# A change to a kernel

A Trainium2 kernel in raw Bass. Each change is traced through the code before it is run; then its result is given, and at the end why.

## The inputs

From the reference program:

~~~python
D_MODEL = 1024
BATCH = 1
SEQ = 512
DEPTH = 1
DEC_BATCH = 1
DEC_SEQ = 512
PAST_LEN = 128
HEAD_DIM = 64
MIX_WIDTH = D_MODEL
A_WIDTH = MIX_WIDTH // 2
B_WIDTH = MIX_WIDTH - A_WIDTH
A_HEADS = A_WIDTH // HEAD_DIM
A_KV_HEADS = A_HEADS // 4
A_GROUP = A_HEADS // A_KV_HEADS
B_HEADS = B_WIDTH // HEAD_DIM
Q_BLOCK = 128
GRID_W = 64
WIN_ROWS = 8
WIN_COLS = 16
ROPE_THETA = 10000.0
ROPE_AXIS_DIM = HEAD_DIM // 2
D_FF = 4 * D_MODEL
EPS = 1e-6
IN_COLS = A_WIDTH + 2 * A_KV_HEADS * HEAD_DIM + 3 * B_WIDTH
kernel_name = "hybrid_gqa_axialrope_natten_encoder"
_drawn_inputs = setup_inputs
def setup_inputs(seed: int = 0) -> dict:
    key = jax.random.key(seed)
    ks = jax.random.split(key, 16)
    f32 = jnp.float32
    def gain(k, shape):
        return (1.0 + 0.02 * jax.random.normal(k, shape)).astype(f32)
    def weight(k, shape, fan_in):
        return (jax.random.normal(k, shape) * fan_in ** -0.5).astype(f32)
    return {
        "x_prompt": jax.random.normal(ks[0], (BATCH, SEQ, D_MODEL), f32),
        "x_sample": jax.random.normal(ks[1], (DEC_BATCH, DEC_SEQ, D_MODEL), f32),
        "norm_attn_g": gain(ks[2], (DEPTH, D_MODEL)),
        "w_in": weight(ks[3], (DEPTH, D_MODEL, IN_COLS), D_MODEL),
        "q_norm_g": gain(ks[4], (DEPTH, HEAD_DIM)),
        "k_norm_g": gain(ks[5], (DEPTH, HEAD_DIM)),
        "nat_rel_bias": (0.1 * jax.random.normal(ks[6], (DEPTH, B_HEADS, 2 * WIN_ROWS - 1, 2 * WIN_COLS - 1))).astype(f32),
        "out_norm_a_g": gain(ks[7], (DEPTH, A_WIDTH)),
        "out_norm_b_g": gain(ks[8], (DEPTH, B_WIDTH)),
        "w_out": weight(ks[9], (DEPTH, MIX_WIDTH, D_MODEL), MIX_WIDTH),
        "norm_mlp_g": gain(ks[10], (DEPTH, D_MODEL)),
        "w_up": weight(ks[11], (DEPTH, D_MODEL, D_FF), D_MODEL),
        "w_down": weight(ks[12], (DEPTH, D_FF, D_MODEL), D_FF),
        "final_norm_g": gain(ks[13], (D_MODEL,)),
    }
def setup_inputs(seed=0):
    import zlib
    import numpy as np
    out = dict(_drawn_inputs(seed))
    spreads = {}
    factors = {'q_norm_g': 5.538,
     'k_norm_g': 4.674,
     'out_norm_a_g': 5.317,
     'out_norm_b_g': 5.513,
     'norm_mlp_g': 3.856,
     'final_norm_g': 2.729}
    for name, (base, spread) in spreads.items():
        noise = np.random.default_rng([zlib.crc32(name.encode()), seed]).standard_normal(out[name].shape)
        drawn = base * np.exp(spread * noise) if base else spread * noise
        out[name] = __import__('jax').numpy.asarray(drawn.astype(out[name].dtype))
    for name, factor in factors.items():
        out[name] = (out[name] * factor).astype(out[name].dtype)
    return out
~~~

## The kernel

This version passes the check below. Parts that the changes do not touch are left out, as marked.

~~~python
from contextlib import ExitStack
import numpy as np
import concourse.bass as bass
from concourse import mybir
F32 = mybir.dt.float32
F32R = mybir.dt.float32r
ALU = mybir.AluOpType
ACT = mybir.ActivationFunctionType
AX_X = mybir.AxisListType.X
P = 128
D = 1024
SEQ = 512
NB = 2
TOK = NB * SEQ
NT = TOK // P
TPB = NT // NB
DT = D // P
HD = 64
AH, KVH, BH = 8, 2, 8
# ... lines 20 to 28 left out
KB0, VB0 = QB0 + BH * HD, QB0 + 2 * BH * HD
# ... lines 30 to 32 left out
TMW = TVB + BH // 2 * A_VW
# ... lines 34 to 47 left out
NA, NBS = NB * AH * TPB, NB * BH * TPB
A_ORDER = [0, 4, 1, 5, 2, 6, 3, 7]
A_HEADS = [(b, h) for b in range(NB) for h in A_ORDER]
B_HEADS = [(b, h) for b in range(NB) for h in range(BH)]
PAIRS = NB * AH // 2
PAIR_SLOTS = 3
HD_SLOTS = 3
STK_SLOTS = 3
# ... lines 56 to 73 left out
def a_out_bank(head):
    return OB_BANK if head == NB * AH - 1 else OA_BANK
# ... lines 76 to 85 left out
def b_at(s, lag=0):
    return s - lag if 0 <= s - lag < NBS else None
# ... lines 88 to 99 left out
FM_BANKS = [4 * b + j for j in range(4) for b in range(NB)]
# ... lines 101 to 109 left out
] + [
    Block("out", "w_out", half * PC, PC, (b,), [(4 * (2 * b + half) + j) % OUT_BANKS for j in range(4)],
          {(0, 0): (1, 1), (1, 0): (2, 0)}.get((b, half)), 3 if b == 0 else 1)
    for b in range(NB) for half in range(2)
# ... lines 114 to 120 left out
PIECE_DOWN = PIECE_UP + NB * DT
# ... lines 122 to 148 left out
UP_BANK = {0: 4, 1: 6, 3: 0, 2: 4, 4: 4, 5: 0, 6: 4}
UP_FRESH = (0, 1, 3)
ROLES = {0: "11", 1: "21", 2: "11", 3: "sum", 4: "12", 5: "22", 6: "21"}
SUMS = {3: 0, 4: 2, 2: 4, 6: 6}
def down_base(c):
    return PIECE_DOWN + 2 * PER_DOWN * c
def up_base(c):
    return down_base(c) - PER_DOWN
def down_piece(c, v, kt):
    return down_base(c) + 2 * place(c, v) + kt
def seven_piece(c, v, kt):
    return up_base(c) + 2 * UP_AT[v] + kt
def seven_done(c, v, j):
    return 2 * VERS * (c - SEVEN) + 2 * UP_AT[v] + j + 1
def copy_no(c, v, j):
    return 6 * (c - SEVEN) + 2 * {0: 0, 3: 1, 2: 2}[v] + j
def phase_of(c, up):
    return 2 * c - 1 if up else 2 * c
def piece_of(c, up, v, kt):
    return seven_piece(c, v, kt) if up else down_piece(c, v, kt)
def sum_no(ph, v, kt):
    return 6 * ph + 2 * (ph // 2) + SUMS[v] + kt
def add_no(c, v, t):
    if c == NCHUNK - 1 and v in (4, 6):
        return TPB * (VERS * c + 5) + LAST_TAIL.index((v, t))
    return TPB * (VERS * c + place(c, v)) + t
def sum_added(c, v, t):
    return TPB * (VERS * c + 5) + t if c == NCHUNK - 1 and v == 4 else add_no(c, v, t)
def bank_added(c, bank):
    return add_no(c, 6 if bank < 4 else 5, bank % 4) + 1
def full_down(c, v, t):
    return add_no(c, v, t) + 1
FULL_BEFORE = [sum(len(x.banks) - 1 for x in BLOCKS[:i]) for i in range(len(BLOCKS) + 1)]
FULL_DOWN = FULL_BEFORE[-1]
NORM_BANKS = {(1, 0): [0, 1, 2, 3], (1, 1): [6, 7],
              (2, 0): [6, 7], (2, 1): [4, 5, 6, 7]}
HSUM_AT = 3 * DT + 4 + 1
def shape_constants():
    t = np.arange(SEQ)
    col, row = t // GH, t % GH
    half = HD // 4
    freqs = (10000.0 ** (-np.arange(half, dtype=np.float32) / np.float32(half))).astype(np.float32)
    cos = np.zeros((SEQ, 2, 2, half), np.float32)
    sin = np.zeros((SEQ, 2, 2, half), np.float32)
    for axis, pos in enumerate((row, col)):
        ang = (pos.astype(np.float32)[:, None] * freqs[None, :]).astype(np.float32)
        cos[:, axis, 0] = cos[:, axis, 1] = np.cos(ang.astype(np.float64))
        sin[:, axis, 0] = -np.sin(ang.astype(np.float64))
        sin[:, axis, 1] = np.sin(ang.astype(np.float64))
    rope = np.stack([cos.reshape(TPB, P, HD), sin.reshape(TPB, P, HD)], 0)
    rope = np.ascontiguousarray(rope.transpose(2, 0, 1, 3)).reshape(P, 2 * TPB * HD)
    mask = np.full((P, 3, NZ, GH), MASKED, np.float32)
    b = np.arange(P) // GH
    for v, tile in enumerate((0, 1, TPB - 1)):
        qc = tile * COLS_PER_TILE + b
        cs = np.clip(qc - WC // 2, 0, GW - WC)
        for z in range(NZ):
            kc = tile * COLS_PER_TILE - WC // 2 + z
            mask[(kc >= cs) & (kc < cs + WC), v, z, :] = 0.0
    return rope, mask.reshape(P, 3 * NZ * GH), np.eye(P, dtype=np.float32)
def encoder_program(nc, xs_in, xTs_in, w_in, bias_tab, w_gains, norm_mlp_gain, final_gain, qk_gains, w_out, w_up, w_down,
                    rope_c, mask_c, ident_c, ys_out, rstd_line):
    with ExitStack() as ctx:
        def sb(name, shape, dt=F32, where=ctx):
            return where.enter_context(nc.sbuf_tensor(name, shape, dt))
        def sem(name):
            return ctx.enter_context(nc.semaphore(name))
        ident = sb("ident", [P, P])
        space = ExitStack()
        turn1_0 = sb("turn1_0", [P, PC], F32, space)
        space.close()
        turnB = sb("turnB", [P, PTB_SLOTS, KW])
        space = ExitStack()
        turn0 = sb("turn0", [P, 2, PC], F32, space)
        space.close()
        k_lo1_1 = sb("k_lo1_1", [P, KVH, SEQ], F32R)
        w_gain = sb("w_gain", [P, 2, DT])
        stat = sb("stat", [P, 4, NT, 2])
        half_ms = sb("half_ms", [P, NT])
        rms = sb("rms", [P, 4, NT, 2])
# ... lines 229 to 235 stand in the diff
        space.close()
        space = ExitStack()
        s4_hi = sb("s4_hi", [P, 4, SEQ], F32R, space)
        space.close()
        w_raw = sb("w_raw", [P, RAW_SLOTS, PC])
        w_hi = sb("w_hi", [P, W_SLOTS, PC], F32R)
        w_lo = sb("w_lo", [P, W_SLOTS, PC], F32R)
        w_pad = sb("w_pad", [P, 32])
        space = ExitStack()
        sqf = sb("sqf", [P, 4, 2, SEQ], F32, space)
        raw11 = sb("raw11", [P, 2, PC], F32, space)
        raw22 = sb("raw22", [P, 2, PC], F32, space)
        space.close()
        biasm = sb("biasm", [P, 3, BH, KW])
        space = ExitStack()
        turn1_1 = sb("turn1_1", [P, PC], F32, space)
        turn2 = sb("turn2", [P, 2, PC], F32, space)
        s2_hi = sb("s2_hi", [P, 4, SEQ], F32R, space)
        s2_lo = sb("s2_lo", [P, 4, SEQ], F32R, space)
        uv_hi = sb("uv_hi", [P, UV_SLOTS, 2, SEQ], F32R, space)
        uv_lo = sb("uv_lo", [P, UV_SLOTS, 2, SEQ], F32R, space)
        s3_hi = sb("s3_hi", [P, 4, SEQ], F32R, space)
        s3_lo = sb("s3_lo", [P, 4, SEQ], F32R, space)
        s4_lo = sb("s4_lo", [P, 4, SEQ], F32R, space)
        space.close()
        space = ExitStack()
        below_sums = sb("below_sums", [P, 3 * PC + 4 * SEQ], F32, space)
        s2_sum = sb("s2_sum", [P, 4, SEQ], F32, space)
        above_s2 = sb("above_s2", [P, 4 * SEQ], F32, space)
        h12 = sb("h12", [P, 4, SEQ], F32, space)
        above_h12 = sb("above_h12", [P, 4 * SEQ], F32, space)
        s1_sum = sb("s1_sum", [P, 4, SEQ], F32, space)
        s3_sum = sb("s3_sum", [P, 4, SEQ], F32, space)
        s4_sum = sb("s4_sum", [P, 4, SEQ], F32, space)
        space.close()
        space = ExitStack()
        below_gain = sb("below_gain", [P, 3 * PC], F32, space)
        out_gain = sb("out_gain", [P, D], F32, space)
        space.close()
        space = ExitStack()
        sB = sb("sB", [P, SB_SLOTS, KW], F32, space)
        probB = sb("probB", [P, PROB_SLOTS, KW], F32, space)
        space.close()
        rope = sb("rope", [P, 2, TPB, HD])
        tab = sb("tab", [P, 4, TPB, HD])
        space = ExitStack()
        rt = sb("rt", [P, 3, QKW], F32, space)
        space.close()
        space = ExitStack()
        stg = sb("stg", [P, 4, SEQ], F32R, space)
        space.close()
        xn = sb("xn", [P, 2, D])
        pj = sb("pj", [P, NT, TMW])
        qkg = sb("qkg", [P, 4, HD])
        hss = sb("hss", [P, NT, AH + KVH])
        negmax = sb("negmax", [P, 2, NA])
        pinv = sb("pinv", [P, NB * (AH + BH), TPB])
# ... lines 293 to 298 stand in the diff
        mask = sb("mask", [P, 3, NZ * GH], F32, space)
        bias_raw = sb("bias_raw", [P, BH, GH * NZ], F32, space)
        space.close()
        space = ExitStack()
        qkb_1 = sb("qkb_1", [P, 2 * BH * HD // P, SEQ], F32, space)
        qkb_0 = sb("qkb_0", [P, 2 * BH * HD // P, SEQ], F32, space)
        space.close()
        space = ExitStack()
        xr_low = sb("xr_low", [P, TPB, D], F32, space)
        turnA_1 = sb("turnA_1", [P, PTA_SLOTS, SEQ], F32, space)
        space.close()
        xr = sb("xr", [P, NT, D])
        space = ExitStack()
        turnA_0 = sb("turnA_0", [P, PTA_SLOTS, SEQ], F32, space)
        vsh_0 = sb("vsh_0", [P, 3, BH // 2 * A_VW], F32, space)
        sqj = sb("sqj", [P, TPB, PC], F32, space)
        sqj_pad = sb("sqj_pad", [P, 2 * DT * SEQ - PTA_SLOTS * SEQ - 3 * (BH // 2) * A_VW - TPB * PC], F32, space)
        k_hh_0 = sb("k_hh_0", [P, KVH, SEQ], F32R, space)
        k_lo1_0 = sb("k_lo1_0", [P, KVH, SEQ], F32R, space)
        q_hl = sb("q_hl", [P, PAIR_SLOTS, 2, SEQ], F32R, space)
        q_hd = sb("q_hd", [P, HD_SLOTS, SEQ], F32R, space)
        stk0 = sb("stk0", [P, 3, SEQ], F32R, space)
        space.close()
        space = ExitStack()
        yo = sb("yo", [P, NT, D], F32, space)
        junk = sb("junk", [P, NT, 2, PC], F32, space)
        space.close()
        hT = [sb(f"hT_{b}", [P, 2, DT, SEQ], F32R) for b in range(NB)]
        turnA, vsh, qkb = (turnA_0, turnA_1), (vsh_0, vsh_1), (qkb_0, qkb_1)
        k_hh, k_lo1 = (k_hh_0, k_hh_1), (k_lo1_0, k_lo1_1)
        ps = [ctx.enter_context(nc.psum_tensor(f"ps{i}", [P, PC], F32)) for i in range(8)]
        xg_ready = sem("xg_ready")
        half_ready = sem("half_ready")
        prep_turned = sem("prep_turned")
        prep_hi = sem("prep_hi")
        prep_lo = sem("prep_lo")
        k_landed = [sem(f"k_landed{b}") for b in range(NB)]
        hd_landed = [sem(f"hd_landed{n}") for n in range(HD_SLOTS)]
        ones_ready = sem("ones_ready")
        line_landed = sem("line_landed")
        row_landed = sem("row_landed")
        stg_ready = sem("stg_ready")
        stk_landed = [sem(f"stk_landed{n}") for n in range(STK_SLOTS)]
        x_left = [sem(f"x_left{t}") for t in range(NT)]
        x_right = [sem(f"x_right{t}") for t in range(NT)]
        w_landed = [sem(f"w_landed{s}") for s in range(RAW_SLOTS)]
        const_landed = sem("const_landed")
        all_ones = sem("all_ones")
        xT_landed = [sem(f"xT_landed{k}") for k in range(DT)]
        pool_landed = sem("pool_landed")
        gain_landed = sem("gain_landed")
        mlp_gain_landed = sem("mlp_gain_landed")
        h_copied = sem("h_copied")
        h_summed = sem("h_summed")
        hs_hi = sem("hs_hi")
        hs_lo = sem("hs_lo")
        seven_full = sem("seven_full")
        blocks_made = sem("blocks_made")
        banks_copied = sem("banks_copied")
        t4_done = sem("t4_done")
        vsh_rest = sem("vsh_rest")
        vsh_landed = [sem(f"vsh_landed{b}") for b in range(NB)]
        xr_landed = [sem(f"xr_landed{b}") for b in range(NB)]
        y_stored = sem("y_stored")
        yrms_ready = sem("yrms_ready")
        yrstd_ready = sem("yrstd_ready")
        y_scaled = sem("y_scaled")
        hi_split = sem("hi_split")
        lo_split = sem("lo_split")
        w_used = sem("w_used")
        bank_full = sem("bank_full")
        act_evac = sem("act_evac")
        dve_evac = sem("dve_evac")
        sumsq = sem("sumsq")
        rms_ready = sem("rms_ready")
        rstd_ready = sem("rstd_ready")
        eps_ready = sem("eps_ready")
        hrms_ready = sem("hrms_ready")
        xn_ready = sem("xn_ready")
        xT_ready = sem("xT_ready")
# ... lines 379 to 391 left out
        sB_done = sem("sB_done")
# ... lines 393 to 409 left out
        uv_hi_ready = sem("uv_hi_ready")
        uv_lo_ready = sem("uv_lo_ready")
        c_added = sem("c_added")
        u_hi_ready = sem("u_hi_ready")
        u_lo_ready = sem("u_lo_ready")
        early_out = [sem(f"early_out{b}") for b in range(NB)]
        late_out = sem("late_out")
        block = ctx.enter_context(nc.Block())
        def over(ap, axis, n):
            shape = list(ap.shape)
            return ap.unsqueeze(axis).to_broadcast(shape[:axis] + [n] + shape[axis:])
        def tok_rows(dram, t):
            rows = dram.rearrange("(r c) d -> c r d", r=GH)
            c0 = (t % TPB) * COLS_PER_TILE
            return rows[c0:c0 + COLS_PER_TILE, :, :]
        def w_piece(n):
            blk, d = BLOCKS[n // DT], n % DT
            dram = {"w_in": w_in, "w_out": w_out, "w_up": w_up}[blk.weight]
            return dram[d * P:(d + 1) * P, blk.col0:blk.col0 + blk.width], blk.width
        def free_slot(eng, n):
            m = n - W_SLOTS
            if m < 0:
                return
            if m < PIECE_DOWN:
                eng.wait_ge(w_used, m + 1)
                return
            c = (m - PIECE_DOWN + PER_DOWN) // (2 * PER_DOWN)
            k = m - up_base(c)
            if m >= down_base(c):
                eng.wait_ge(down_full, 4 * (VERS * c + (m - down_base(c)) // 2 + 1))
            else:
                eng.wait_ge(seven_full, 2 * VERS * (c - SEVEN) + 2 * (k // 2 + 1))
        def up_part(w, slot, kt):
            return w[:, slot, kt * UC:(kt + 1) * UC]
        def raw_block(role, ph, kt):
            if role in ("11", "22"):
                return (raw11 if role == "11" else raw22)[:, kt, :]
            n = ({"12": 0, "21": 1, "sum": 2}[role] - ph) % 3
            return (turn1_0, turn1_1)[kt][:, :] if n == 1 else (turn0 if n == 0 else turn2)[:, kt, :]
        def weight(c, up, v, kt):
            return raw_block(ROLES[v], phase_of(c, up), kt)
        def wait_weight(eng, c, up, v, kt):
            ph = phase_of(c, up)
            if v in (0, 1, 5):
                eng.wait_ge(b_landed[{0: 0, 1: 2, 5: 3}[v]], 32 * (ph + 1))
            elif v == 6 and not up:
                eng.wait_ge(t4_done, 2 * c + kt + 1)
            else:
                eng.wait_ge(t_done, sum_no(ph, v, kt) + 1)
        def operand(name):
            return {"A11": (hT[0][:, 0, 0:4], hT[0][:, 1, 0:4]), "A12": (hT[0][:, 0, 4:8], hT[0][:, 1, 4:8]),
                    "S1": (hT[1][:, 0, 0:4], hT[1][:, 1, 0:4]), "A21": (hT[1][:, 0, 0:4], hT[1][:, 1, 0:4]),
                    "A22": (hT[1][:, 0, 4:8], hT[1][:, 1, 4:8]), "S2": (s2_hi, s2_lo), "S3": (s3_hi, s3_lo),
                    "S4": (s4_hi, s4_lo)}[name]
        def h_part(name, part, kt):
            return operand(name)[part][:, kt, :]
        def h_f32(name, part, kt):
            return operand(name)[part][:, kt, :].bitcast(F32)
        def u_source(name, kt):
            return sqf[:, {"A11": 0, "S2": 0, "A12": 1, "S4": 1, "S1": 2, "S3": 2, "A22": 3}[name], kt, :]
        def split_waits_raw(eng, n):
            eng.wait_ge(w_landed[n % RAW_SLOTS], (n // RAW_SLOTS + 1) * 16)
        def wait_bank(eng, full_before, pos, nbanks, last_piece):
            if pos < nbanks - 1:
                eng.wait_ge(bank_full, full_before + (pos + 1))
            else:
                eng.wait_ge(w_used, last_piece + 1)
        ACT0, DVE0 = 12, 28
        DVE1 = DVE0 + 2 * NT
        def half_of(t, late):
            return slice(PC, D) if late == (t < TPB) else slice(0, PC)
        LAST_SQUARES = [(t, late) for late in (False, True) for t in range(TPB)] + [
            (4, False), (5, False), (4, True), (6, False), (7, False), (5, True), (6, True), (7, True)]
        STORE_ORDER = [(0, True), (1, True), (0, False), (1, False), (2, True), (3, True), (2, False), (4, True),
                       (4, False), (3, False), (5, True), (5, False), (6, True), (6, False), (7, True), (7, False)]
        def late_square_no(t):
            return SQ0[3] + LAST_SQUARES.index((t, True))
        def early_square_no(t):
            return SQ0[3] + LAST_SQUARES.index((t, False))
        def added_of(t, late):
# ... lines 490 to 496 stand in the diff
        def _(sp):
            def load_x(t, dst, landed):
                sp.dma_start(dst, tok_rows(xs_in[t // TPB], t)).then_inc(landed, 16)
            def load_x_half(t, h):
                cols = slice(h * PC, (h + 1) * PC)
                sp.dma_start(pj[:, t, cols], tok_rows(xs_in[t // TPB], t)[:, :, cols]).then_inc((x_left, x_right)[h][t], 16)
            def load_piece(n, src, width):
                if n >= RAW_SLOTS:
                    sp.wait_ge(lo_split, n - RAW_SLOTS + 1)
                sp.dma_start(w_raw[:, n % RAW_SLOTS, 0:width], src).then_inc(w_landed[n % RAW_SLOTS], 16)
            def load_pieces(n0, n1):
                for n in range(n0, n1):
                    src, width = w_piece(n)
                    load_piece(n, src, width)
            def load_xT(b, k):
                if b:
                    sp.wait_ge(hT_lo_ready, k + 1)
                sp.dma_start(qkb_0[:, k, :], xTs_in[b][k * P:(k + 1) * P, :]).then_inc(xT_landed[k], 16)
            def load_x_tile(t):
                load_x_half(t, 0)
                load_x_half(t, 1)
            def write_line(t0, t1):
                sp.wait_ge(rstd_ready, t1)
                for t in range(t0, t1):
                    sp.dma_start(rstd_line[0:1, t * P:(t + 1) * P].rearrange("o q -> q o"), rstd[:, 0, t, 0:1]).then_inc(
                        line_landed, 16)
            load_xT(0, 0)
            sp.dma_start(w_gain[:, :, :].rearrange("p m d -> p (m d)"), w_gains).then_inc(gain_landed, 16)
            load_pieces(0, 1)
            for k in range(1, DT):
                load_xT(0, k)
                load_pieces(k, k + 1)
            for t in range(TPB // 2):
                load_x_tile(t)
            for k in range(6):
                load_xT(1, k)
                load_pieces(DT + k, DT + k + 1)
                if k == 0:
                    for t in range(TPB // 2, TPB):
                        load_x_tile(t)
            load_x_tile(4)
            load_xT(1, 6)
            load_pieces(DT + 6, DT + 7)
            load_x_tile(5)
            load_xT(1, 7)
            load_pieces(DT + 7, 2 * DT)
            load_x_tile(6)
            load_x_tile(7)
            load_pieces(2 * DT, 2 * DT + 3)
            sp.dma_start(rope[:, :, :, :].rearrange("p a t d -> p (a t d)"), rope_c).then_inc(pool_landed, 16)
            sp.dma_start(qkg[:, :, :].rearrange("p a d -> p (a d)"),
                         qk_gains[0:1, :].to_broadcast([P, 4 * HD])).then_inc(pool_landed, 16)
            sp.dma_start(mask[:, :, :].rearrange("p v z -> p (v z)"), mask_c).then_inc(pool_landed, 16)
            for h in range(BH):
                src = bass.AP(bias_tab.tensor, h * BLEN, [[1, COLS_PER_TILE], [BROW, GH], [1, GH * NZ]])
                sp.dma_start(bias_raw[:, h, :], src).then_inc(pool_landed, 16)
                if h < DT - 3:
                    load_pieces(2 * DT + 3 + h, 2 * DT + 4 + h)
                if h == 0:
                    write_line(0, TPB)
            sp.dma_start(ident[:, :], ident_c).then_inc(const_landed, 16)
            load_pieces(3 * NT, 3 * NT + 3)
            write_line(TPB, NT)
            load_pieces(3 * NT + 3, 3 * NT + 6)
            sp.wait_ge(line_landed, 16 * NT)
            sp.dma_start(rstd_row[:, :, :].rearrange("p b q -> p (b q)"),
                         rstd_line[0:1, :].to_broadcast([P, TOK])).then_inc(row_landed, 16)
            load_pieces(3 * NT + 6, PIECE_OUT)
            def load_stack(head):
                sp.wait_ge(stg_ready, head // 2 + 1)
                if head >= STK_SLOTS:
                    sp.wait_ge(sB_done, TPB * (head - STK_SLOTS + 1))
                rows = slice(head % 2 * HD, (head % 2 + 1) * HD)
                landed = stk_landed[head % STK_SLOTS]
                for part, dst in enumerate((slice(0, HD), slice(HD, P))):
                    sp.dma_start(stk_at(head)[dst, 0, :].bitcast(F32), stg[rows, part, :].bitcast(F32)).then_inc(landed, 16)
                    sp.dma_start(stk_at(head)[dst, 1:3, :].bitcast(F32), stg[rows, 2:4, :].bitcast(F32)).then_inc(landed, 16)
            top, bottom = slice(0, HD), slice(HD, P)
            def copy_k(b):
                sp.wait_ge(prep_hi, PREP_NO["K", b] + 1)
                k = k_hh[b]
                sp.dma_start(k[bottom, 0, :].bitcast(F32), k[top, 0, :].bitcast(F32)).then_inc(k_landed[b], 16)
                sp.dma_start(k[top, 1, :].bitcast(F32), k[bottom, 1, :].bitcast(F32)).then_inc(k_landed[b], 16)
            def copy_q(head):
                sp.wait_ge(prep_hi, PREP_NO["Q", head // 2] + 1)
                if head >= HD_SLOTS:
                    sp.wait_ge(st_done, TPB * (head - HD_SLOTS + 1))
                rows = (top, bottom)[head % 2]
                sp.dma_start(q_hd[rows, head % HD_SLOTS, :].bitcast(F32),
                             q_hl[rows, (head // 2) % PAIR_SLOTS, head % 2, :].bitcast(F32)).then_inc(
                                 hd_landed[head % HD_SLOTS], 16)
            def load_vsh(b, c0, c1, landed):
                t0 = b * TPB
                sp.dma_start(vsh[b][0:64, :, c0:c1], pj[64:P, t0:t0 + 3, TVB + c0:TVB + c1]).then_inc(landed, 16)
# ... lines 591 to 601 stand in the diff
            sp.wait_ge(rope_done, NT)
# ... lines 603 to 609 stand in the diff
                        copy_q(head)
                if s == PREPS[PREP_NO["K", 1]][0] + 3:
                    copy_k(1)
                if s == 6:
                    load_vsh(1, 0, TMW - TVB, vsh_landed[1])
# ... lines 615 to 622 stand in the diff
            for t in range(TPB, NT):
                load_pieces(PIECE_OUT + 2 * t - TPB, PIECE_OUT + 2 * t - TPB + 2)
                load_x(t, xr[:, t, :], xr_landed[1])
            load_pieces(PIECE_OUT + 2 * NT - TPB, PIECE_UP)
            def load_down(c, n):
                r0, c0 = c * FC + (n // 2) * UC, (n % 2) * PC
                for kt in range(2):
                    sp.dma_start(raw_block(("11", "12", "21", "22")[n], phase_of(c, False), kt),
                                 w_down[r0 + kt * P:r0 + (kt + 1) * P, c0:c0 + PC]).then_inc(b_landed[n], 16)
            def load_seven(c, n):
                c0 = c * FC + (n % 2) * UC
                for kt in range(2):
                    r0 = (n // 2) * 4 * P + kt * 2 * P
                    dst = raw_block(("11", "12", "21", "22")[n], phase_of(c, True), kt)
                    sp.dma_start(dst.rearrange("p (k c) -> p k c", k=2), w_up[r0:r0 + 2 * P, c0:c0 + UC].rearrange(
                        "(k p) c -> p k c", p=P)).then_inc(b_landed[n], 16)
            def wait_raw(n, c, up):
                sp.wait_ge(lo_split, piece_of(c, up, {1: 3, 0: 2, 2: 4, 3: 5}[n], 1) + 1)
                if n == 0:
                    if up:
                        sp.wait_ge(t_done, sum_no(phase_of(c, up), 6, 1) + 1)
                    else:
                        sp.wait_ge(t4_done, 2 * (c + 1))
            sp.wait_ge(yA_written, NB * AH)
            sp.wait_ge(yB_written, NB * BH)
            for n in (0, 1, 3, 2):
                load_down(0, n)
            load_pieces(PIECE_UP, PIECE_DOWN)
            for c in range(SEVEN, S_CH):
                for n in (1, 0, 2, 3):
                    wait_raw(n, c - 1, False)
                    load_seven(c, n)
                for n in (1, 0, 2, 3):
                    wait_raw(n, c, True)
                    load_down(c, n)
            sp.wait_ge(seven_full, 2 * VERS * (S_CH - SEVEN))
            sp.dma_start(out_gain[:, :], final_gain.to_broadcast([P, D])).then_inc(gain_landed, 16)
            for t, late in STORE_ORDER:
                if late:
                    sp.wait_ge(late_out, t + 1)
                else:
                    sp.wait_ge(early_out[t // TPB], t % TPB + 1)
                cols = half_of(t, late)
                sp.dma_start(tok_rows(ys_out[t // TPB], t)[:, :, cols], yo[:, t, cols]).then_inc(y_stored, 16)
            sp.wait_ge(y_stored, 16 * len(STORE_ORDER))
        def norm_no(m, t):
            return m * NT + t - (TPB if m else 0)
        def y_part(t, j):
            if j == 0:
                return pj[:, t, 0:D // 2].rearrange("p (g c) -> p g c", c=2 * HD)
            return pj[:, t, TVB:TMW].rearrange("p (g c) -> p g c", c=A_VW)[:, :, 1:1 + 2 * HD]
        def norm_src(m, t):
            if m == 0:
                return [(pj[:, t, 0:D], 0, D)]
            if m == 1:
                return [(pj[:, t, 0:D // 2].rearrange("p (g c) -> p g c", c=2 * HD), 0, D // 2),
                        (pj[:, t, TVB:TMW].rearrange("p (g c) -> p g c", c=A_VW)[:, :, 1:1 + 2 * HD], D // 2, D)]
            return [(xr[:, t, :], 0, D)]
        def norm_dst(m, t, c0, c1):
            dst = xn[:, t % 2, c0:c1]
            return dst.rearrange("p (g c) -> p g c", c=2 * HD) if m == 1 else dst
        SQ0 = [0, NT, 3 * NT, 4 * NT]
        def norm_src_wait(eng, m, t):
            if m == 0:
                eng.wait_ge(x_left[t], 16)
                eng.wait_ge(x_right[t], 16)
            elif m == 1:
                eng.wait_ge(yA_written, AH * (t // TPB + 1))
                eng.wait_ge(yB_written, BH * (t // TPB + 1))
            else:
                eng.wait_ge(dve_evac, DVE0 + NT * (t // TPB) + TPB + t % TPB + 1)
        def act_square(act, m, t):
            norm_src_wait(act, m, t)
            if m * NT + t >= 2:
                act.wait_ge(xT_ready, 2 * ((m - 1) * NT + t - 1))
            parts = norm_src(m, t)
            for g, (src, c0, c1) in enumerate(parts):
                nc.scalar.activation(norm_dst(m, t, c0, c1), src, ACT.Square,
                                     accum_out=stat[:, m, t, g:g + 1]).then_inc(sumsq, 1)
            n = len(parts)
# ... lines 703 to 841 left out
        def _(pe):
# ... lines 843 to 888 left out
            def run_block(i, bank_wait, also=None):
# ... lines 890 to 892 left out
                for k in range(DT - 2 if paired else DT):
# ... lines 894 to 897 left out
                    if i < NB:
# ... lines 899 to 940 left out
            def turn_prep(n):
                what, m = PREPS[n][1]
                b = m if what == "K" else m // (PAIRS // NB)
                c0 = TKA if what == "K" else (m % (PAIRS // NB)) * P
# ... lines 945 to 984 left out
            def score_b(n):
                q = n % TPB
                head = n // TPB
                if q == 0:
                    pe.wait_ge(stk_landed[head % STK_SLOTS], 64 * (head // STK_SLOTS + 1))
# ... lines 990 to 995 left out
                mm.then_inc(sB_done, 1)
# ... lines 997 to 1006 left out
            def values_a(u):
# ... lines 1008 to 1010 left out
                if u == NA - TPB:
                    pe.wait_ge(yB_written, NB * BH)
# ... lines 1013 to 1067 left out
            def out_wait(i):
                def wait(pos, bank):
                    if i in (0, 2):
                        wait_turned(1, (i // 2) * TPB + pos)
                    if i == 0 and BLOCKS[N_PJ].banks[pos] == OB_BANK:
                        pe.wait_ge(yA_written, NB * AH)
# ... lines 1074 to 1160 left out
        def _(act):
# ... lines 1162 to 1327 left out
            def run_blocks(i0, i1, at_end):
                for i in range(i0, i1):
                    for k in range(DT):
# ... lines 1331 to 1334 left out
                        if i < NB:
# ... lines 1336 to 1372 left out
            def exp_a(u):
# ... lines 1374 to 1378 left out
                if u == TPB * AH:
                    act.wait_ge(stg_ready, PAIRS // NB)
# ... lines 1381 to 1392 left out
            def y_square(i):
                t, j = i // 2, i % 2
                if i == 0:
                    act.wait_ge(yA_written, AH)
                    act.wait_ge(yB_written, BH)
# ... lines 1398 to 1462 left out
        def _(dve):
# ... lines 1464 to 1724 left out
            def run_blocks(i0, i1, at_end):
                for i in range(i0, i1):
                    for k in range(DT):
# ... lines 1728 to 1734 left out
                        if i < NB:
# ... lines 1736 to 1788 left out
            def bias_max(n):
                (b, h), q = B_HEADS[n // TPB], n % TPB
                dve.wait_ge(sB_done, n + 1)
# ... lines 1792 to 1868 left out
        def _(pool):
# ... lines 1870 to 1881 left out
            pool.wait_ge(pool_landed, 16 * (3 + BH))
            for v, (w0, z0, n) in enumerate(B_VALID):
                for h in range(BH):
# ... lines 1885 to 1922 left out
            def stage(pair):
                b, j = pair // (PAIRS // NB), pair % (PAIRS // NB)
# ... lines 1925 to 1927 left out
                else:
                    for head in (2 * pair - 2, 2 * pair - 1):
                        pool.wait_ge(stk_landed[head % STK_SLOTS], 64 * (head // STK_SLOTS + 1))
                q, k = qkb[b][:, j, :], qkb[b][:, BH * HD // P + j, :]
# ... lines 1932 to 2004 left out
def kernel(**inputs):
# ... lines 2006 to 2016 left out
    bias = np.asarray(inputs["nat_rel_bias"])[0, :, ::-1, ::-1].reshape(BH, -1)
# ... lines 2018 to 2038 left out
~~~

## The check

Each version is built for the chip and then run in the instruction-level simulator with its race detector on. The run must end, and the outputs must be finite and agree with the reference within bounds. A version can fail by a data race, a semaphore race, a deadlock, NaN or inf, wrong values, a read of memory that it has not written, or a refusal by the build. The simulator fills memory that was never written with NaN and refuses most reads of bytes that still belong to an earlier tile.

## Change 1, to the kernel above

~~~diff
--- before.py
+++ after.py
@@ -229,7 +229,8 @@
         rstd = sb("rstd", [P, 4, NT, 2])
         eps = sb("eps", [P, 1])
         space = ExitStack()
-        stk12 = sb("stk12", [P, STK_SLOTS - 1, 3, SEQ], F32R, space)
+        stk2 = sb("stk2", [P, 3, SEQ], F32R, space)
+        below_k = sb("below_k", [P, 3 * SEQ], F32, space)
         k_hh_1 = sb("k_hh_1", [P, KVH, SEQ], F32R, space)
         gap = sb("gap", [P, PC], F32, space)
         vsh_1 = sb("vsh_1", [P, 3, BH // 2 * A_VW], F32, space)
@@ -293,6 +294,9 @@
         rstd_row = sb("rstd_row", [P, NB, SEQ])
         ones = sb("ones", [P, P])
         row_pad = sb("row_pad", [P, 864 - SEQ - P])
+        space = ExitStack()
+        stk1 = sb("stk1", [P, 3, SEQ], F32R, space)
+        space.close()
         mlp_gain = sb("mlp_gain", [P, D])
         gain_pad = sb("gain_pad", [P, 1024])
         space = ExitStack()
@@ -490,7 +494,7 @@
             v = (5 if t < TPB else 6) if late else (1 if t < TPB else 4)
             return sum_added(NCHUNK - 1, v, t % TPB) + 1
         def stk_at(head):
-            return stk0 if head % STK_SLOTS == 0 else stk12[:, head % STK_SLOTS - 1, :, :]
+            return (stk0, stk1, stk2)[head % STK_SLOTS]
         def copy_slot(head):
             return max(PREPS[PREP_NO["Q", head // 2]][0] + 3, TPB * (head - HD_SLOTS) + A0 + LAG_S + TPB + 1)
         @block.sync
@@ -591,11 +595,12 @@
                 sp.dma_start(vsh[b][64:P, :, c0:c1], pj[0:64, t0 + 1:t0 + 4, TVB + c0:TVB + c1]).then_inc(landed, 16)
             sp.wait_ge(w_used, PIECE_OUT - DT)
             load_stack(0)
+            load_stack(1)
             copy_k(0)
             copy_q(0)
             copy_q(1)
             sp.wait_ge(lo_split, PIECE_OUT)
-            load_stack(1)
+            load_stack(2)
             sp.wait_ge(w_used, PIECE_OUT)
             sp.wait_ge(act_evac, ACT0)
             sp.wait_ge(dve_evac, DVE0)
@@ -603,7 +608,7 @@
             load_vsh(0, 0, A_VW, vsh_landed[0])
             load_vsh(0, A_VW, TMW - TVB, vsh_rest)
             for s in range(NBS):
-                if s % TPB == 0 and s // TPB + 2 < NB * BH:
+                if s and s % TPB == 0 and s // TPB + 2 < NB * BH:
                     load_stack(s // TPB + 2)
                 for head in range(2, NB * AH):
                     if s == copy_slot(head):
@@ -615,8 +620,8 @@
             sp.wait_ge(stg_ready, PAIRS)
             for t in range(TPB):
                 load_x(t, xr[:, t, :], xr_landed[0])
+            sp.wait_ge(sB_done, NBS)
             sp.dma_start(mlp_gain[:, :], norm_mlp_gain.to_broadcast([P, D])).then_inc(mlp_gain_landed, 16)
-            sp.wait_ge(sB_done, NBS)
             load_pieces(PIECE_OUT, PIECE_OUT + RAW_SLOTS)
             sp.wait_ge(vA_done, NA)
             sp.wait_ge(st_done, NA)
~~~

### Trace

1. The hunks, in order.
 - `stk12` ([P,2,3,SEQ]) becomes `stk2` ([P,3,SEQ]) plus the filler `below_k`.
 - `stk1` ([P,3,SEQ], F32R) is laid in a closed space just before `mlp_gain`.
 - `stk_at` picks from three tensors.
 - In the SP stream, `load_stack(1)` moves ahead of `copy_k(0)`, and `load_stack(2)` takes its old place after `lo_split`.
 - The loop skips s=0.
 - The `mlp_gain` DMA moves behind `sB_done >= NBS`.

2. Addresses. `stk12` took 2·3·512 = 3072 floats per partition. `stk2` + `below_k` take 1536 + 1536 = 3072, so `k_hh_1`, `gap` and `vsh_1` keep their addresses. `stk1` closes before `mlp_gain`, so nothing after it moves. It needs 1536 floats, and `mlp_gain` + `gain_pad` give 2048. It therefore covers all of `mlp_gain` and 512 floats of `gain_pad`, and stops short of `mask`, `bias_raw` and `qkb`. Growth is nil.

3. Does another early tenant use the `stk1` bytes? The spaces opened before `rope` start at the `rope` address. `rope` + `tab` are 512 + 1024 floats and `xn` is 2048; `pj` is NT rows of TMW, at least 8·1024, before the small tensors. `stk1` thus lies well over 11776 floats up. `out_gain` reaches only 2560. `sB`/`probB` have slot counts in omitted lines, but they work while `pj` and `stg` are live, and `stg` begins at 1536. The large sums `s3_sum` and `s4_sum` belong to the later weight phase, which SP enters after `yB_written >= NB * BH`. No early tenant shows.

4. Does `load_stack(1)` come too early? It waits `stg_ready >= 1//2+1 = 1`, the same stage as head 0, and no slot wait applies since 1 < 3. Its destination has no earlier tenant, so it needs no `lo_split` wait. It sends four DMAs of 16, giving 64 on `stk_landed[1]`, which is what `score_b` waits for (`64 * (1//3 + 1)`).

5. Does `stk2` land on live weights? It starts where `w_raw` later starts, over raw slots 0 to 2 (PC floats each). `load_stack(2)` follows `sp.wait_ge(lo_split, PIECE_OUT)`, and `load_piece` itself uses `lo_split` as the release of a raw slot. Next refill: `load_pieces(PIECE_OUT, ...)` after `sB_done >= NBS`. Closed on both sides.

6. Ring by hand. Heads 0, 1, 2 are loaded before the loop. s=4 loads head 3 into `stk0` after `sB_done >= 4`; s=8 loads head 4 into `stk1` after 8; s=12 loads head 5 into `stk2` after 12. s=52 loads head 15 after `sB_done >= 52`; s=56 would be 16 and is refused. Every head is loaded once. `sB_done` rides on the matmul (`mm.then_inc(sB_done, 1)`), and matmuls complete in program order, as the Trainium skill's TensorE page says, so the count covers the slot's readers.

7. Can `load_stack(2)` block SP for ever? It waits `stg_ready >= 2`, now before the `vsh` loads. `stage(1)` on Pool waits `stk_landed` for heads 0 and 1, each at 64. Both DMAs precede `load_stack(2)` on SP, so that pair makes no cycle. `copy_k(0)`, `copy_q(0)` and `copy_q(1)` are also ahead. A cycle would need Pool to reach `stage(1)` only after work that depends on `vsh_landed[0]`, `vsh_rest` or a later SP load. Pool's order around `stage` is left out, so this stays a residual risk; no printed line makes the cycle.

8. Does the earlier `stage(1)` overwrite `stg` too soon? It may now run before `lo_split` reaches PIECE_OUT, but its two waits cover all eight DMAs reading pair 0 from `stg`. `stage(0)` already writes that same tensor, so overlap with `xn` or `rt` is met no earlier than at `stage(0)`. The evacuation waits for `qkb[0]` are in omitted lines.

9. `mlp_gain` against `stk1`. Head 13 is the last in slot 1 (13 % 3 = 1). The gain DMA now follows `sB_done >= 64`, past head 13's scores and hence its loads, which those scores awaited. The old place, after `stg_ready`, would not have covered them. Does the delay starve anything? SP already needed `sB_done >= NBS` one line later, and no added wait depends on the gain.

10. Legality. The DMAs keep the same `[dst, 0, :]` and `[dst, 1:3, :]` shapes with the same bitcasts. Uses of `stk12` in omitted lines cannot be excluded, but the accessor `stk_at` is the printed path.

11. Forecast: a pass. The riskiest access is the gain DMA over `stk1`, closed by the moved `sp.wait_ge(sB_done, NBS)`. The remaining doubt is a deadlock through Pool's unseen order before `stage(1)`, followed by a hidden dependency of `stage(1)` on the old timing.

Verdict before the run: it passes the check (chance of passing: 77 in 100).

### Result

The version passed the check.

## Why change 1 passed

A near version failed with a data race:

~~~text
RaceCondition: I-235: this dma_start's destination overlaps its source; nothing orders one packet's write against another packet's read of the same bytes (measured torn on trn2 when they ride different engines)
~~~

From that version to this one:

~~~diff
--- before.py
+++ after.py
@@ -286,7 +286,4 @@
         stg = sb("stg", [P, 4, SEQ], F32R, space)
         space.close()
-        space = ExitStack()
-        stk1 = sb("stk1", [P, 3, SEQ], F32R, space)
-        space.close()
         xn = sb("xn", [P, 2, D])
         pj = sb("pj", [P, NT, TMW])
@@ -298,4 +295,7 @@
         ones = sb("ones", [P, P])
         row_pad = sb("row_pad", [P, 864 - SEQ - P])
+        space = ExitStack()
+        stk1 = sb("stk1", [P, 3, SEQ], F32R, space)
+        space.close()
         mlp_gain = sb("mlp_gain", [P, D])
         gain_pad = sb("gain_pad", [P, 1024])
@@ -621,6 +621,6 @@
             for t in range(TPB):
                 load_x(t, xr[:, t, :], xr_landed[0])
+            sp.wait_ge(sB_done, NBS)
             sp.dma_start(mlp_gain[:, :], norm_mlp_gain.to_broadcast([P, D])).then_inc(mlp_gain_landed, 16)
-            sp.wait_ge(sB_done, NBS)
             load_pieces(PIECE_OUT, PIECE_OUT + RAW_SLOTS)
             sp.wait_ge(vA_done, NA)
~~~

The easiest place to break was the address of `stk1`, because `load_stack` copies out of `stg` into whatever `stk_at(head)` returns. In the near version `stk1` was opened right after the `stg` space closed, so both began at the same offset.

For head 1, `rows` is 64:128. The bottom copy writes `stk_at(head)[dst, 1:3, :]`, floats 512 to 1536, and reads `stg[rows, 2:4, :]`, floats 1024 to 2048, on the same partitions. They share floats 1024 to 1536. That is the overlap the message reports. It names the instruction by id alone, so which head's copy is I-235 is not shown; the even heads of that slot overlap in the same way in their top copy. The deciding rule, that nothing orders one packet's write against another packet's read of the same bytes, is the message's; it gives different engines only as where tearing was measured on trn2. The DMA skill page likewise says nothing orders work across the 16 engines.

`load_stack` also stands in the passing kernel; there `stk_at` returned `stk0` or `stk12`, neither placed on `stg`.

Now `stk1` opens after `row_pad`. Counted from `rope`, `stg` spans 1536 to 3584, while `stk1` lies beyond `xn` and `pj`, past 11776, so source and destination are disjoint. The new place shares bytes with `mlp_gain`, hence the moved `sp.wait_ge(sB_done, NBS)`: 64 scores include head 13's, the last in that slot. What omitting that wait would do is not run.

By the printed waits, which cover the stack copies but not the scores, the near version would also have let later `stage` calls write over live `stk1` data (part of `stage` is left out); the message does not report it, and this version lacks that overlap.

On a chip. No chip run of this version is shown, and a pass in the simulator leaves that open.

The trace in hindsight. Steps 2, 3 and 9 decided it: the offsets put `stg` at 1536 and `stk1` above 11776, and `sB_done >= 64` covers head 13. The sums recount correctly (1536 − 1024 = 512 floats of `gain_pad`; 512 + 1024 + 2048 + 8192 = 11776). The trace did not ask whether a stack copy's source and destination overlap, which was the near version's fault, though step 3's offsets answer it. Steps 7 and 8 rested on left-out Pool lines, and step 3 on the unprinted `sB`/`probB` sizes; step 10 left unseen uses of `stk12` open. The passing run settles those doubts for the simulator.

To carry over. When a stack buffer is moved into closed-space memory, compare its bytes with the source of the DMA that fills it, partition by partition, and then order the next tenant's write behind the buffer's last reader.
